# A change to a kernel

A Trainium2 kernel in raw Bass. Each change is traced through the code before it is run; then its result is given, and at the end why.

## The inputs

From the reference program:

~~~python
D_MODEL = 2048
BATCH = 1
SEQ = 256
DEPTH = 2
CHUNK = 64
N_MIXERS = 2
N_A = (DEPTH + N_MIXERS - 1) // N_MIXERS
N_B = DEPTH // N_MIXERS
NORM_EPS = 1e-6
SGU_BLOCK = 128
SGU_WIDTH = 2 * D_MODEL
SGU_GROUPS = 16
SGU_GROUP_DIM = SGU_WIDTH // SGU_GROUPS
MLA_HEADS = 16
Q_LORA_RANK = 448
KV_LORA_RANK = 512
QK_NOPE_DIM = 128
QK_ROPE_DIM = 64
V_HEAD_DIM = 128
MLA_WIDTH = MLA_HEADS * V_HEAD_DIM
ROPE_THETA = 10000.0
Q_BLOCK = 128
DEPTH_2 = 1
HG_HEADS = 8
HG_KDIM = 128
HG_VDIM = 128
HG_QF = HG_HEADS * HG_KDIM
HG_WIDTH = HG_HEADS * HG_VDIM
HG_CHUNK = 64
AT_HEADS = 16
AT_KV_HEADS = 2
AT_HEAD_DIM = 64
AT_GROUP = AT_HEADS // AT_KV_HEADS
AT_WIDTH = AT_HEADS * AT_HEAD_DIM
AT_KV_WIDTH = AT_KV_HEADS * AT_HEAD_DIM
WINDOW = 128
BLOCK = 128
D_FF = 4 * D_MODEL
EPS = 1e-6
SPLIT_SIZES = (HG_QF, HG_QF, HG_WIDTH, HG_WIDTH, AT_WIDTH, AT_KV_WIDTH, AT_KV_WIDTH, D_MODEL, D_MODEL)
D_IN = sum(SPLIT_SIZES)
_drawn_inputs = setup_inputs
def setup_inputs(seed=0):
    out = dict(first_inputs(seed))
    for name, value in second_inputs(seed + 1).items():
        if name != "x":
            out[name + "_2"] = value
    return out
def setup_inputs(seed=0):
    import zlib
    import numpy as np
    out = dict(_drawn_inputs(seed))
    spreads = {}
    factors = {'ada_b': 2.765,
     'sgu_norm_g': 5.411,
     'sgu_b_s': 4.506,
     'mla_q_norm_g': 7.779,
     'mla_kv_norm_g': 3.465,
     'q_norm_2': 3.831,
     'k_norm_2': 5.216,
     'sinks_2': 27.317}
    for name, (base, spread) in spreads.items():
        noise = np.random.default_rng([zlib.crc32(name.encode()), seed]).standard_normal(out[name].shape)
        drawn = base * np.exp(spread * noise) if base else spread * noise
        out[name] = __import__('jax').numpy.asarray(drawn.astype(out[name].dtype))
    for name, factor in factors.items():
        out[name] = (out[name] * factor).astype(out[name].dtype)
    return out
~~~

## The kernel

This version passes the check below. Parts that the changes do not touch are left out, as marked.

~~~python
from collections import namedtuple
from contextlib import ExitStack, contextmanager
import concourse.bass as bass
import numpy as np
from concourse import mybir
ALU = mybir.AluOpType
ACT = mybir.ActivationFunctionType
F32 = mybir.dt.float32
F32R = mybir.dt.float32r
BF16 = mybir.dt.bfloat16
U32 = mybir.dt.uint32
AX = mybir.AxisListType.X
P = 128
T = 2
S = 256
D = 2048
KT = D // P
W2 = 4096
NB = 512
EPS = 1e-6
# ... lines 21 to 24 left out
LAND = 96
# ... lines 26 to 28 left out
C_ID, C_TRI, C_ROPE, C_MASK, C_DIST, C_SLOPE, C_SIN, C_EVEN, C_END = 0, 128, 256, 512, 896, 1280, 1296, 1552, 1554
A_C, A_PRE, A_POST, A_MIX, A_FFN, A_KVG, A_ROWS = 0, 16, 48, 80, 96, 112, 116
B_ADA, B_BS, B_QG, B_ROWS = 0, 96, 112, 116
def constants():
# ... lines 33 to 53 left out
    def __init__(self, base=0):
        self.base, self.each, self.turn = base, 0, None
# ... lines 56 to 61 left out
        self.raw, self.chunk, self.acc, self.stg, self.tg, self.ada, self.nrm, self.dv, self.ac, self.po, self.head, self.swa, self.hg, self.sq, self.kept, self.bsq, self.sums, self.read, self.parts = self.by.values()
# ... lines 63 to 72 left out
        c.turn, c.base = None, start[k] + n_turns * c.each
# ... lines 74 to 130 left out
def ffn_plan():
# ... lines 132 to 135 left out
    for kind, c, b in FFN_UNITS:
# ... lines 137 to 141 left out
        for s in slabs:
# ... lines 143 to 145 left out
            landed[s] = LAND * times[k]
# ... lines 147 to 164 left out
def build(nc, d, out):
    ctx = ExitStack()
    with ctx:
        def sb(name, shape, dt=F32):
            return ctx.enter_context(nc.sbuf_tensor(name, shape, dt))
        def sem(name):
            return ctx.enter_context(nc.semaphore(name))
        cst = sb("cst", [P, C_END])
# ... lines 173 to 183 stand in the diff
        rows = sb("rows", [P, 272])
        ss, var, sd, rstd = (sb(k, [P, T]) for k in ("ss", "var", "sd", "rstd"))
        bss = sb("bss", [P, T, 4])
        xss = sb("xss", [P, T, 4])
        early = sb("early", [P, 1])
        cnt = sb("cnt", [P, T, 8, 6])
        agg, nmr = sb("agg", [P, 2 * T]), sb("nmr", [P, T])
        tick = sb("tick", [P, 1])
        a_hi = ctx.enter_context(nc.sbuf_tensor("a_hi", [P, KT, S], F32R, align_bytes=2 * CW))
        a_lo = ctx.enter_context(nc.sbuf_tensor("a_lo", [P, KT, S], F32R, align_bytes=2 * CW))
        hi = ctx.enter_context(nc.sbuf_tensor("hi", [P, CHUNKS, CW], F32R, align_bytes=2 * CW))
        lo = ctx.enter_context(nc.sbuf_tensor("lo", [P, CHUNKS, CW], F32R, align_bytes=2 * CW))
        x = sb("x", [P, T, D])
        v = sb("v", [P, T, W2])
        with nc.sbuf_tensor("y", [P, T, D], F32) as y:
# ... lines 199 to 201 left out
        raw = sb("raw", [P, RAWS, 2 * CW])
        stage = sb("stage", [P, T, NB])
        tf = sb("tf", [P, 2, NB])
        acc, acc_s, acc_b = sb("acc", [P, NB]), sb("acc_s", [P, NB]), sb("acc_b", [P, NB])
        with nc.sbuf_tensor("ws", [P, 16, P], F32) as ws, nc.sbuf_tensor("wt", [P, 16, P], F32) as wt, \
                nc.sbuf_tensor("gain", [P, W2], F32) as gain:
            xt = gain[:, :].rearrange("p (k s) -> p k s", k=KT)
        with ExitStack() as over:
# ... lines 210 to 224 left out
            nrm = ov("nrm", [P, 3, T, 18])
            w_nm, w_sum, w_es, w_rec = (ov(k, [P, T]) for k in ("w_nm", "w_sum", "w_es", "w_rec"))
            h_n = ov("h_n", [P, 3, T])
        b_hi = ctx.enter_context(nc.sbuf_tensor("b_hi", [P, KT, S], F32R, align_bytes=2 * CW))
        b_lo = ctx.enter_context(nc.sbuf_tensor("b_lo", [P, KT, S], F32R, align_bytes=2 * CW))
# ... lines 230 to 232 left out
        grow = v[:, 0, 0:D]
# ... lines 234 to 238 left out
        junk = stage[:, :, :].rearrange("p t n -> p (t n)").bitcast(BF16)
# ... lines 240 to 245 left out
        sums = cst[:, C_ROPE:C_SLOPE].rearrange("p (k s) -> p k s", k=4)
        first_kept, shared = acc_b[:, :], tf[:, 1, :]
        shared_12, shared_22 = acc[:, :], acc_s[:, :]
        ident = cst[:, C_ID:C_ID + P]
        tri = cst[:, C_TRI:C_TRI + P]
        ps = ctx.enter_context(nc.psum_tensor("ps", [P, 8, NB], F32))
# ... lines 252 to 259 stand in the diff
        t_turned, t_kept, t_hi, t_lo = (sem(k) for k in ("t_turned", "t_kept", "t_hi", "t_lo"))
        n_ss, n_var, n_sd, n_rstd, n_out = (sem(k) for k in ("n_ss", "n_var", "n_sd", "n_rstd", "n_out"))
        v_ready, ln_done, sp_turned, sp_kept, sp_mixed, vm_act, vm_vec = (sem(k) for k in ("v_ready", "ln_done", "sp_turned", "sp_kept", "sp_mixed", "vm_act", "vm_vec"))
        gain_cols, gate_turned, x_updated = sem("gain_cols"), sem("gate_turned"), sem("x_updated")
        dv_step, po_step = sem("dv_step"), sem("po_step")
        c_ready, kr_kept = sem("c_ready"), sem("kr_kept")
        m_qn_kept, m_kn_kept, m_v_kept, m_roped, m_scored, m_maxed, m_exped, m_turned, m_ptk, m_pv, m_rcp, m_out = (
            sem(k) for k in ("m_qn_kept", "m_kn_kept", "m_v_kept", "m_roped", "m_scored", "m_maxed", "m_exped", "m_turned", "m_ptk", "m_pv", "m_rcp", "m_out"))
        y_ready = sem("y_ready")
        q_cur, w_scored, w_maxed, w_exped, w_turned, w_ptk, w_pv, w_rcp, w_out = (
            sem(k) for k in ("q_cur", "w_scored", "w_maxed", "w_exped", "w_turned", "w_ptk", "w_pv", "w_rcp", "w_out"))
        h_in, h_fg, h_log, h_turned, h_cumk, h_diff, h_exp, h_prod, h_amm, h_am, h_ktk, h_upd, h_st, h_om, h_sq, h_v1, h_sd1, h_done = (
            sem(f"h_{k}") for k in ("in", "fg", "log", "turned", "cumk", "diff", "exp", "prod", "amm", "am", "ktk", "upd", "st", "om", "sq", "v1", "sd1", "done"))
        q_ss, q_sd, q_normed, q_turned, q_kept = (sem(k) for k in ("q_ss", "q_sd", "q_normed", "q_turned", "q_kept"))
        stored, ws_landed, ln_scaled = sem("stored"), sem("ws_landed"), sem("ln_scaled")
        vu_done = sem("vu_done")
        block_sq, gate_kept, y_gated = sem("block_sq"), sem("gate_kept"), sem("y_gated")
        gate_written, gate_landed = sem("gate_written"), sem("gate_landed")
        half_done, x_done = sem("half_done"), sem("x_done")
        xt_kept, rounded, scales, centred = sem("xt_kept"), sem("rounded"), sem("scales"), sem("centred")
        lb_diff, lb_exp, h_gn, h_kf = (sem(k) for k in ("lb_diff", "lb_exp", "h_gn", "h_kf"))
        wt_zero, h_a_zero = sem("wt_zero"), sem("h_a_zero")
        lb_ready = sem("lb_ready")
        w_mixed, x_mixed, x_mixed_hi, x_mixed_lo, p1_kept, up_relu = (
            sem(k) for k in ("w_mixed", "x_mixed", "x_mixed_hi", "x_mixed_lo", "p1_kept", "up_relu"))
        block = ctx.enter_context(nc.Block())
        def kslab(w, r, col, width=NB, kts=4):
            return w.rearrange("(k p) n -> p k n", p=P)[:, kts * r:kts * (r + 1), bass.ds(col, width)]
        def slab_read(sp, r):
            by_lo, count = LAST_READS[r]
            sp.wait_ge(lo_ready if by_lo else ada_read, count)
        def load(sp, n, *parts):
            k = n.raw.base % RAWS
            if n.raw.base >= RAWS:
                slab_read(sp, n.raw.base - RAWS)
            for place, source, adds in parts:
                sp.dma_start(place(raw[:, k, :]), source).then_inc(landed[k], adds)
            n.raw.base += 1
        def whole(kts=4, width=NB):
            return lambda s: s[:, 0:kts * width].rearrange("p (k n) -> p k n", k=kts)
        def sp_block(sp, n, w, col, k0=0, slabs=4, ada=None, half=0):
            for g in range(slabs):
                load(sp, n, (whole(), kslab(w, k0 + g, col), LAND))
                if ada is not None and g % 2:
                    load(sp, n, (whole(), kslab(ada[0], 2 * half + g // 2, ada[1]), LAND))
        def sp_pairs(sp, n, w, col, n_turns, k0=0, slabs=4, ada=None):
            for i in range(n_turns):
                for b in range(2):
                    a = None if ada is None else (ada[0], i * NB + ada[1])
                    sp_block(sp, n, w, i * (2 * NB) + (col + b * NB), k0, slabs, a, b)
# ... lines 310 to 320 stand in the diff
                (ra[A_FFN:A_FFN + 16], d["norm_ffn_2"].rearrange("a (r q) -> (a r) q", q=P)),
                (ra[A_KVG:A_KVG + 4], d["mla_kv_norm_g"].rearrange("a (r q) -> (a r) q", q=P)),
                (rb[B_ADA:B_ADA + 96], d["ada_b"].rearrange("a (r q) -> (a r) q", q=P)),
                (rb[B_BS:B_BS + 16], d["sgu_b_s"].rearrange("a g t -> (a g) t")),
                (rb[B_QG:B_QG + 4, 0:112], d["mla_q_norm_g"].rearrange("a (r q) -> (a r) q", q=112)),
            ]
# ... lines 327 to 341 stand in the diff
                    for b in range(4):
                        for g in range(4):
                            load(sp, n, (whole(), kslab(m, g, col + b * NB), LAND))
                            if g:
                                s = 3 * b + g - 1
                                sums = kslab(ada0, s, 9 * NB) if s < 4 else kslab(ada1, s % 4, (s // 4 - 1) * NB)
                                load(sp, n, (whole(), sums, LAND))
                elif j < 4:
                    sp_pairs(sp, n, m, col, 2, k0=k0, ada=(ada1, (2 * j - 2) * NB) if j else (ada0, 10 * NB))
            for b in range(4):
                for g in range(4):
                    load(sp, n, (whole(), kslab(wo, 4 + g, b * NB), LAND))
                    if g in ((1, 2) if b == 3 else (1, 3)):
                        load(sp, n, (whole(), kslab(ada1, 2 * (b % 2) + (1 if g > 1 else 0), (6 + b // 2) * NB), LAND))
            w = d["mla_w_in"][0]
            for g in range(8):
                if g < 4:
                    load(sp, n, (whole(), kslab(w, g, 448), LAND))
                else:
                    load(sp, n, (lambda s: whole()(s)[:, :, 0:448], kslab(w, g - 4, 0, 448), LAND))
            wk = w.rearrange("(k p) n -> p k n", p=P)
            load(sp, n, *((lambda s, q=q: whole(16, P)(s)[:, :, q * 32:(q + 1) * 32], wk[:, :, 960 + q // 2 * 32:992 + q // 2 * 32],
                           LAND - 48 if q == 3 else 16) for q in range(4)))
# ... lines 365 to 382 left out
            for r in range(len(chunks) // 2):
                parts = [p for e in range(2) for p in head_parts(*chunks[2 * r + e], e)]
                adds = [LAND - 16 * (len(parts) - 1)] + [16] * (len(parts) - 1)
                load(sp, n, *((place, source, add) for (place, source), add in zip(parts, adds)))
                if r % 2:
                    load(sp, n, (whole(), kslab(ada1, r // 2 % 4, (8 + r // 8) * NB), LAND))
            sp_pairs(sp, n, d["mla_w_out"][0], 0, 2)
            w = d["w_in_2"][0]
            for g in range(2):
                load(sp, n, (whole(8, 256), kslab(w, g, 5120, 256, 8), LAND))
            for b in range(2):
                sp_block(sp, n, w, 4096 + b * NB)
# ... lines 395 to 406 left out
            for slot, free, kind, c, b, s in FFN_LOADS:
# ... lines 408 to 416 left out
                sp.dma_start(to(raw[:, slot, :]), source).then_inc(landed[slot], LAND)
            o = out.rearrange("b (t p) n -> p (b t) n", p=P)
            for b in range(3):
                sp.wait_ge(stage_free, 2 + STAGED - 8 + 2 * (b + 1))
                sp.dma_start(o[:, :, b * NB:(b + 1) * NB], x[:, :, b * NB:(b + 1) * NB]).then_inc(stored, 16)
            for t, at in ((0, slice(D - NB, D)), (1, slice(D - NB, D - NB // 2))):
                sp.wait_ge(x_done, t + 1)
                sp.dma_start(o[:, t, at], x[:, t, at]).then_inc(stored, 16)
            sp.wait_ge(stored, 6 * 16)
# ... lines 426 to 457 left out
        def act_result(act, n, dst, func=ACT.Copy, aset=None, width=NB, normed=False):
            act.wait_ge(chunk_used, n.chunk.at(CHUNKS))
            if normed:
                act.wait_ge(n_rstd, n.nrm.base)
            for t in range(T):
# ... lines 463 to 466 left out
                nc.scalar.activation(to, ps[:, 2 * s + t, 0:width], func, scale=rstd[:, t:t + 1] if normed else 1.0).then_inc(acc_free, 1)
# ... lines 468 to 470 left out
        def mla_out(act, h):
            act.wait_ge(m_pv, 1 + h + 1)
            act.wait_ge(m_rcp, h + 1)
            for t in range(T):
                nc.scalar.activation(v[:, t, D + h * P:D + (h + 1) * P], ps[:, 5, t * P:(t + 1) * P], ACT.Copy,
                                     scale=m_rec[:, t:t + 1]).then_inc(m_out, 1)
# ... lines 477 to 493 left out
        def act_block_squares(act, n, src, b, waits=True):
            if waits:
                act.wait_ge(stage_free, 2 + n.stg.base)
            for t in range(T):
                act.wait_ge(block_sq, n.bsq.at(1))
                nc.scalar.activation(block_junk[:, t * NB:(t + 1) * NB], src[:, t, b * NB:(b + 1) * NB], ACT.Square,
                                     accum_out=bss[:, t, b:b + 1]).then_inc(block_sq, 1)
                n.bsq.base += 1
        def act_pairs_squared(act, n, dst, src, raws=8):
            with turns(act, n, 2, raw=raws, chunk=16, acc=4, stg=0 if dst else 4, bsq=4) as i:
                for b in range(2):
# ... lines 505 to 507 left out
                    for t in range(T):
# ... lines 509 to 513 left out
                        nc.scalar.activation(block_junk[:, t * NB:(t + 1) * NB], src[:, t, cols], ACT.Square,
                                             accum_out=bss[:, t, bass.ds(i * 2 + b, 1)]).then_inc(block_sq, 1)
                        n.bsq.base += 1
        def act_block_squared(act, n, b):
            cols = slice(b * NB, (b + 1) * NB)
            act_result(act, n, lambda t: y[:, t, cols])
            for t in range(T):
                act.wait_ge(acc_free, n.acc.at(3 + t))
                act.wait_ge(block_sq, n.bsq.at(1))
                nc.scalar.activation(gated_junk[:, t * NB:(t + 1) * NB], y[:, t, cols], ACT.Square,
                                     accum_out=bss[:, t, b:b + 1]).then_inc(block_sq, 1)
                n.bsq.base += 1
        def act_squares(act, n, src, ready=None):
            for t in range(T):
                if ready is not None:
                    act.wait_ge(x_updated, ready + t + 1)
                one = src(t)
                if n.sq.base or t:
                    act.wait_ge(n_ss, n.sq.base + t)
                nc.scalar.activation(junk[:, 0:one.shape[-1]], one, ACT.Square, accum_out=ss[:, t:t + 1]).then_inc(n_ss, 1)
            n.sq.base += 2
        def act_root(act, n):
            act.wait_ge(n_var, n.nrm.base + 1)
            if n.nrm.base:
                act.wait_ge(n_rstd, n.nrm.base)
            nc.scalar.activation(sd[:, :], var[:, :], ACT.Sqrt).then_inc(n_sd, 1)
            n.nrm.base += 1
# ... lines 541 to 558 left out
        def act_tile_root(act, n, t):
            act.wait_ge(n_var, n.nrm.base + 1)
            act.wait_ge(n_rstd, n.nrm.base)
            nc.scalar.activation(sd[:, t:t + 1], var[:, t:t + 1], ACT.Sqrt).then_inc(n_sd, 1)
            n.nrm.base += 1
        def act_tile_square(act, n, t, s):
            act.wait_ge(block_sq, n.bsq.at(1))
            act.wait_ge(n_ss, n.sq.base)
            nc.scalar.activation(tile_junk[:, 0:NB], ps[:, 2 * s + t, :], ACT.Square, accum_out=bss[:, t, 3:4]).then_inc(block_sq, 1)
            n.bsq.base += 1
        def act_x_square(act, n, t, b, updated):
            act.wait_ge(x_updated, updated)
            act.wait_ge(n_ss, n.sq.base - b % 2)
            nc.scalar.activation(tile_junk[:, b % 2 * NB:(b % 2 + 1) * NB], x[:, t, b * NB:(b + 1) * NB], ACT.Square, accum_out=xss[:, t, b:b + 1]).then_inc(n_ss, 1)
            n.sq.base += 1
        def act_pair(act, n, i, t, p, layer, rounds_only=False):
            act.wait_ge(t_turned, n.tg.base + 1)
            to = slice(t * P, (t + 1) * P)
            for e in range(0 if rounds_only else 2):
                k, bank = 2 * p + e, ps[:, 4 + i % 4, e * P:(e + 1) * P]
                if layer is None:
                    ins = nc.scalar.activation(a_hi[:, k, to], bank, ACT.Copy, scale=va[:, A_MIX + k:A_MIX + k + 1])
                else:
                    if i >= 4 and e == 0:
                        act.wait_ge(t_lo, n.tg.base - 3)
                    ins = nc.scalar.activation(turned_x[:, i % 4, e, :], bank, ACT.Identity,
                                               bias=mod[:, layer, k:k + 1], scale=hscale[:, k:k + 1])
# ... lines 586 to 593 left out
        def act_mixed_pair(act, n, up=None, between=None, late=None):
            place = FFN_PLACES[n.chunk.base]
            first = n.chunk.base
            def relu(t, second):
                one = v[:, t, up + second * NB:up + (second + 1) * NB]
                nc.scalar.activation(one, one, ACT.Relu, scale=rstd[:, t:t + 1]).then_inc(up_relu, 1)
            for s in range(PAIR):
# ... lines 601 to 608 left out
                if up is not None and s in (13, 14):
                    act.wait_ge(acc_free, n.acc.at(s - 8))
                    act.wait_ge(n_rstd, n.nrm.base)
# ... lines 612 to 619 left out
                    act.wait_ge(acc_free, done + t)
                    relu(t, 1)
            return None if up is None else second_block
        def act_sums(act, k, x_set):
            act.wait_ge(x_mixed, k)
            nc.scalar.activation(sum_hi[:, x_set, :, :], sums, ACT.Copy).then_inc(x_mixed_hi, 1)
# ... lines 626 to 638 stand in the diff
            for g in range(8):
                act.wait_ge(t_turned, g + 1)
                nc.scalar.activation(xt[:, 2 * g:2 * g + 2, :], ps[:, 3 + g % 2, :].rearrange("p (k s) -> p k s", k=2), ACT.Copy).then_inc(xt_kept, 1)
            def modulated(p):
                act.wait_ge(scales, p + 1)
                if p:
                    act.wait_ge(t_lo, 2 * p)
                for g in range(2 * p, 2 * p + 2):
                    for k in range(2 * g, 2 * g + 2):
                        ins = nc.scalar.activation(tf[:, g % 2, k % 2 * S:(k % 2 + 1) * S], xt[:, k, :], ACT.Identity,
                                                   bias=mod[:, 0, k:k + 1], scale=hscale[:, k:k + 1])
                    ins.then_inc(t_kept, 1)
                act_split(act, n, 2, a_hi[:, 4 * p:4 * p + 4, :], modulated=True, fresh=True)
            def scaled(k):
# ... lines 653 to 655 left out
                for t in range(T):
                    piece = v[:, t, g * NB:(g + 1) * NB]
                    nc.scalar.activation(piece, piece, ACT.Identity, bias=nmr[:, t:t + 1], scale=rstd[:, t:t + 1]).then_inc(ln_scaled, 1)
# ... lines 659 to 667 left out
            for p in range(PHASES):
                for j in range(PHASE_W):
# ... lines 670 to 672 left out
                    if p < 3 and j == 9:
                        modulated(p + 1)
                        if p == 2:
                            act.dma_start(gain[:, :], d["sgu_norm_g"][0].partition_broadcast(P)).then_inc(gain_landed, 16)
                    if p == 1 and j < 4:
                        place, name = [(rows[:, 0:128], "hg_norm_2"), (rows[:, 128:192], "q_norm_2"), (rows[:, 192:256], "k_norm_2"),
                                       (rows[:, 256:272], "sinks_2")][j]
                        act.dma_start(place, d[name][0].partition_broadcast(P)).then_inc(rows_landed, 16)
# ... lines 681 to 684 left out
                    if p == 3 and j:
                        gelu(j - 1)
                        if j == 9:
                            act_root(act, n)
                        if j == 11:
                            scaled(0)
            def biased(g):
                act.wait_ge(sp_mixed, 2 * SPATIAL.index(g) + 1)
                for e in range(2):
                    gg = 2 * g + e
                    ins = nc.scalar.activation(v[:, 0, gg * S:(gg + 1) * S], ps[:, 4, e * S:(e + 1) * S],
                                               ACT.Identity, bias=vb[:, B_BS + gg:B_BS + gg + 1])
# ... lines 697 to 714 left out
            for b, banks in enumerate((0, 2, 0)):
# ... lines 716 to 718 left out
                for t in range(T):
                    act.wait_ge(stage_free, n.stg.at(t + 1))
                    act.wait_ge(block_sq, n.bsq.at(1))
                    nc.scalar.activation(block_junk[:, t * NB:(t + 1) * NB], y[:, t, b * NB:(b + 1) * NB], ACT.Square,
                                         accum_out=bss[:, t, b:b + 1]).then_inc(block_sq, 1)
# ... lines 724 to 780 left out
            def exped(h):
                act.wait_ge(m_maxed, h + 1)
                for t in range(T):
                    c0, c1 = (0, P) if t == 0 else (P, 3 * P)
                    nc.scalar.activation(m_s[:, c0:c1], m_s[:, c0:c1], ACT.Exp, bias=m_max[:, t:t + 1],
                                         accum_out=m_sum[:, t:t + 1]).then_inc(m_exped, 1)
# ... lines 787 to 789 left out
            act.dma_start(lb, d["lb_logits_2"][0].partition_broadcast(P)).then_inc(rows_landed, 16)
# ... lines 791 to 876 left out
            def head_roots(k):
                h0, h1 = QK_HEADS[k]
                act.wait_ge(q_ss, k + 1)
                nc.scalar.activation(nrm[:, 1, :, h0:h1], nrm[:, 0, :, h0:h1], ACT.Sqrt).then_inc(q_sd, 1)
# ... lines 881 to 887 left out
            def mixed_turn(half, i, first=False, last=False):
                for e in range(2):
                    act_steps(act, n, 2)
                    act.wait_ge(w_maxed, n.swa.at(1))
                    for t in range(T):
                        c0, c1 = (0, P) if t == 0 else (P, 3 * P)
                        nc.scalar.activation(swa_s[:, c0:c1], swa_s[:, c0:c1], ACT.Exp, bias=w_nm[:, t:t + 1],
                                             accum_out=w_sum[:, t:t + 1]).then_inc(w_exped, 1)
                    nc.scalar.activation(w_es[:, :], w_nm[:, :], ACT.Exp,
                                         bias=rows[:, bass.ds(i * 2 + (256 + 8 * half + e), 1)]).then_inc(w_exped, 1)
# ... lines 898 to 900 left out
                    for t in range(T):
                        nc.scalar.activation(y[:, t, bass.ds(i * P + (1024 + half * 512 + e * 64), 64)],
                                             ps[:, 6, t * 64:(t + 1) * 64], ACT.Copy, scale=w_rec[:, t:t + 1]).then_inc(w_out, 1)
# ... lines 904 to 908 left out
                nc.scalar.activation(h_q[:, :, :], part(0), ACT.Silu).then_inc(h_in, 1)
                act.wait_ge(h_done, n.hg.at(1))
                nc.scalar.activation(h_gate[:, :, :], part(3), ACT.Silu).then_inc(h_in, 1)
# ... lines 912 to 920 left out
                nc.scalar.activation(h_e[:, 1, :], h_d[:, 0, :], ACT.Exp, scale=-1.0).then_inc(h_exp, 1)
                nc.scalar.activation(h_e[:, 2, :], h_cum[:, :], ACT.Exp).then_inc(h_exp, 1)
                nc.scalar.activation(h_e[:, 3, :], h_d[:, 1, :], ACT.Exp, scale=-1.0).then_inc(h_exp, 1)
# ... lines 924 to 928 left out
                for t in range(T):
                    nc.scalar.activation(h_junk[:, t, :], ps[:, 5, t * P:(t + 1) * P], ACT.Square,
                                         accum_out=h_n[:, 0, t:t + 1]).then_inc(h_sq, 1)
                act.wait_ge(h_v1, n.hg.at(1))
                nc.scalar.activation(h_n[:, 1, :], h_n[:, 0, :], ACT.Sqrt).then_inc(h_sd1, 1)
# ... lines 934 to 949 left out
            gained = lambda g: act_split(act, n, 1, b_hi[:, 2 * g:2 * g + 2, :], fresh=True,
                                         scale=lambda k: va[:, A_FFN + 2 * g + k:A_FFN + 2 * g + k + 1])
# ... lines 952 to 1041 left out
        def ada_sum(dve, n, a, out=acc, chains=(ps[:, 6, :], acc_b[:, :])):
            k = n.raw.base % RAWS
            here = LAND * (n.raw.base // RAWS + 1)
            if n.raw.turn is not None:
                here = n.raw.turn * (LAND // RAWS * n.raw.each) + here
            dve.wait_ge(landed[k], here)
            for j in range(4):
                w, c = raw[:, k, j * NB:(j + 1) * NB], cond[:, 4 * a + j:4 * a + j + 1]
                to = chains[j % 2]
                if a or j >= 2:
                    dve.wait_ge(ada_read, n.read.at(-1))
                    ins = nc.vector.scalar_tensor_tensor(out=out[:, :] if a == j == 3 else to, in0=w, scalar=c, in1=to, op0=ALU.mult, op1=ALU.add)
                else:
                    if n.sums.base:
                        dve.wait_ge(ada_acc, n.sums.at())
                    ins = nc.vector.tensor_scalar(to, w, c, None, ALU.mult)
                ins.then_inc(ada_read, 1)
                n.read.base += 1
            if a == 3:
                dve.wait_ge(ada_read, n.read.at())
                nc.vector.tensor_tensor(out[:, :], chains[0], out[:, :], ALU.add).then_inc(ada_acc, 1)
                n.sums.base += 1
            n.raw.base += 1
# ... lines 1065 to 1091 left out
        def dve_root(dve, n, width):
            nc.vector.tensor_scalar(var[:, :], ss[:, :], 1.0 / width, EPS, ALU.mult, ALU.add).then_inc(n_var, 1)
            dve.wait_ge(n_sd, n.nrm.base + 1)
            nc.vector.reciprocal(rstd[:, :], sd[:, :]).then_inc(n_rstd, 1)
            n.nrm.base += 1
            dve.wait_ge(n_rstd, n.nrm.base)
        def dve_norm(dve, n, width):
            n.sq.base += 2
            dve.wait_ge(n_ss, n.sq.base)
# ... lines 1101 to 1151 left out
        def norm_x(dve, n):
            dve_norm(dve, n, D)
            for t in range(T):
                nc.vector.tensor_scalar(y[:, t, :], x[:, t, :], rstd[:, t:t + 1], None, ALU.mult).then_inc(n_out, 1)
# ... lines 1156 to 1176 left out
        def dve_tile_ss(dve, n, t, squares):
            then(dve, n, nc.vector.tensor_reduce(ss[:, t:t + 1], squares[:, t:t + 1, :], AX, ALU.add))
            nc.vector.tensor_scalar(var[:, t:t + 1], ss[:, t:t + 1], 1.0 / D, EPS, ALU.mult, ALU.add).then_inc(n_var, 1)
        def dve_tile_rstd(dve, n, t):
            dve.wait_ge(n_sd, n.nrm.base + 1)
            nc.vector.reciprocal(rstd[:, t:t + 1], sd[:, t:t + 1]).then_inc(n_rstd, 1)
            n.nrm.base += 1
            dve.wait_ge(n_rstd, n.nrm.base)
# ... lines 1185 to 1192 left out
        def dve_x_normal(dve, t, b):
            at = slice(b * NB, (b + 1) * NB)
            nc.vector.tensor_scalar(y[:, t, at], x[:, t, at], rstd[:, t:t + 1], None, ALU.mult).then_inc(n_out, 1)
# ... lines 1196 to 1203 left out
        def dve_pair(dve, n, i, t, p, layer):
            dve.wait_ge(t_hi, n.tg.base + 1)
            to = slice(t * P, (t + 1) * P)
            if layer is None:
                for e in range(2):
                    k = 2 * p + e
                    ins = nc.vector.scalar_tensor_tensor(out=a_lo[:, k, to], in0=ps[:, 4 + i % 4, e * P:(e + 1) * P],
                                                         scalar=va[:, A_MIX + k:A_MIX + k + 1], in1=a_hi[:, k, to].bitcast(F32),
# ... lines 1212 to 1260 left out
        def keep_gate(dve, layer):
            dve.wait_ge(gate_turned, layer + 1)
            nc.vector.tensor_copy(gate_t[:, :], ps[0:KT, 6 + layer, 0:P]).then_inc(gate_kept, 1)
        def gate_cols(dve, n, layer):
            nc.vector.tensor_tensor(gpost[:, :], mod[:, layer, 32:48], va[:, A_POST + 16 * layer:A_POST + 16 * layer + 16],
                                    ALU.mult).then_inc(gain_cols, 1)
# ... lines 1267 to 1287 stand in the diff
            ada_sum(dve, n, 3, acc_s, early)
            def modulated(p):
                dve.wait_ge(ada_kept, 1 + n.ada.base)
                k4, c4 = slice(4 * p, 4 * p + 4), slice(16 + 4 * p, 20 + 4 * p)
                nc.vector.tensor_tensor(mod[:, 0, k4], mod[:, 0, k4], vb[:, B_ADA + 4 * p:B_ADA + 4 * p + 4], ALU.add)
                then(dve, n, nc.vector.tensor_tensor(mod[:, 0, c4], mod[:, 0, c4], vb[:, B_ADA + 16 + 4 * p:B_ADA + 20 + 4 * p], ALU.add))
                nc.vector.scalar_tensor_tensor(out=hscale[:, k4], in0=mod[:, 0, c4], scalar=1.0,
                                               in1=va[:, A_PRE + 4 * p:A_PRE + 4 * p + 4], op0=ALU.add, op1=ALU.mult).then_inc(scales, 1)
# ... lines 1296 to 1306 left out
            def phase_sum(m):
                j = m % PHASE_W
                if m < FIRST and j < (PHASE_A if m < FIRST - PHASE_W else LAST_A):
                    ada_sum(dve, n, j % 4, (acc, acc_s)[j // 4], early)
# ... lines 1311 to 1317 left out
            for p in range(PHASES):
                for j in range(PHASE_W):
# ... lines 1320 to 1342 left out
                    if p == 3 and j == 9:
# ... lines 1344 to 1347 left out
                        nc.vector.tensor_scalar(var[:, :], agg[:, :].rearrange("p (t k) -> p t k", k=2)[:, :, 1], 1.0, EPS, ALU.mult, ALU.add).then_inc(n_var, 1)
                    if p == 3 and j == 10:
                        dve.wait_ge(n_sd, n.nrm.base + 1)
                        nc.vector.reciprocal(rstd[:, :], sd[:, :]).then_inc(n_rstd, 1)
                        n.nrm.base += 1
                        dve.wait_ge(n_rstd, n.nrm.base)
                        nc.vector.scalar_tensor_tensor(out=nmr[:, :], in0=agg[:, :].rearrange("p (t k) -> p t k", k=2)[:, :, 0], scalar=-1.0,
                                                       in1=rstd[:, :], op0=ALU.mult, op1=ALU.mult).then_inc(centred, 1)
# ... lines 1356 to 1422 left out
            dve.wait_ge(n_ss, n.sq.base)
# ... lines 1424 to 1448 left out
            n.sq.base += 4
            dve.wait_ge(n_ss, n.sq.base)
# ... lines 1451 to 1460 left out
            cq = [v[:, t, D:D + 448] for t in range(T)]
            ckv = [v[:, t, D + 448:D + 960] for t in range(T)]
# ... lines 1463 to 1465 left out
            for t in range(T):
                nc.vector.tensor_scalar(ckv[t], ckv[t], rstd[:, t:t + 1], None, ALU.mult).then_inc(c_ready, 1)
            dve_steps(dve, n, 6)
            dve_split(dve, n, 2, b_hi[:, 4:8, :], b_lo[:, 4:8, :], scale=lambda k: va[:, A_KVG + k:A_KVG + k + 1])
# ... lines 1470 to 1473 left out
            for t in range(T):
                nc.vector.tensor_scalar(cq[t], cq[t], rstd[:, t:t + 1], None, ALU.mult).then_inc(c_ready, 1)
            dve_steps(dve, n, 1)
            def rotate(bank, c0, to, signal):
                first, second, sin = slice(0, 64), slice(64, P), slice(C_SIN, C_SIN + S)
                nc.vector.tensor_tensor(m_t, ps[:, bank, c0:c0 + S], cst[:, C_ROPE:C_ROPE + S], ALU.mult)
                nc.vector.tensor_tensor(m_t2[first], ps[second, bank, c0:c0 + S], cst[second, sin], ALU.mult)
                then(dve, n, nc.vector.tensor_tensor(m_t2[second], ps[first, bank, c0:c0 + S], cst[first, sin], ALU.mult))
                nc.vector.tensor_tensor(to, m_t, m_t2, ALU.add).then_inc(signal, 1)
            def keys_rotated():
                rotate(6, 0, m_kr, kr_kept)
                dve.wait_ge(kr_kept, 1)
                nc.vector.tensor_scalar(m_kr_odd, m_kr, cst[:, C_EVEN + 1:C_EVEN + 2], None, ALU.mult).then_inc(kr_kept, 1)
                nc.vector.tensor_scalar(m_kr, m_kr, cst[:, C_EVEN:C_EVEN + 1], None, ALU.mult).then_inc(kr_kept, 1)
            def masked(h):
                dve.wait_ge(m_scored, h + 1)
                then(dve, n, nc.vector.scalar_tensor_tensor(out=m_s, in0=ps[:, 6, 0:384], scalar=MLA_SCALE,
                     in1=cst[:, C_MASK:C_MASK + 384], op0=ALU.mult, op1=ALU.add))
# ... lines 1492 to 1494 left out
            def turned(h):
                dve.wait_ge(m_exped, 2 * (h + 1))
                nc.vector.reciprocal(m_rec, m_sum).then_inc(m_rcp, 1)
                dve.wait_ge(m_turned, h + 1)
                nc.vector.tensor_copy(m_pt, ps[:, 7, 0:384]).then_inc(m_ptk, 1)
            def ada_due():
                done = n.chunk.base + AHEAD - HEADS_C
# ... lines 1502 to 1507 stand in the diff
            dve_steps(dve, n, 1)
            ada_due()
            dve_split(dve, n, 2, b_hi, b_lo, 112, scale=lambda k: vb[0:112, B_QG + k:B_QG + k + 1])
            for k in range(4):
                dve_steps(dve, n, 1)
# ... lines 1513 to 1570 left out
            dve.wait_ge(rows_landed, 80)
# ... lines 1572 to 1599 left out
            dve.wait_ge(n_ss, n.sq.base)
# ... lines 1601 to 1621 left out
            dve.wait_ge(n_ss, n.sq.base)
# ... lines 1623 to 1633 left out
            def head_squares(k, evicted=None):
                h0, h1 = QK_HEADS[k]
                dve.wait_ge(acc_free, n.acc.base + 4 if evicted is None else evicted)
                sq = v[:, :, W2 - NB:W2 - NB + 64 * (h1 - h0)]
# ... lines 1638 to 1641 left out
                nc.vector.tensor_scalar(nrm[:, 0, :, h0:h1], nrm[:, 0, :, h0:h1], 1.0 / 64, EPS, ALU.mult, ALU.add).then_inc(q_ss, 1)
# ... lines 1643 to 1688 left out
            def mixed_turn(half, i, first=False, last=False):
                for e in range(2):
# ... lines 1691 to 1702 left out
                    nc.vector.reciprocal(w_rec[:, :], w_sum[:, :]).then_inc(w_rcp, 1)
# ... lines 1704 to 1737 left out
                nc.vector.tensor_scalar(h_n[:, 0, :], h_n[:, 0, :], 1.0 / P, EPS, ALU.mult, ALU.add).then_inc(h_v1, 1)
# ... lines 1739 to 1762 left out
            gained = lambda g: dve_split(dve, n, 1, b_hi[:, 2 * g:2 * g + 2, :], b_lo[:, 2 * g:2 * g + 2, :],
                                         scale=lambda k: va[:, A_FFN + 2 * g + k:A_FFN + 2 * g + k + 1])
# ... lines 1765 to 1790 left out
            for c in range(4):
                for p in range(2):
# ... lines 1793 to 1795 left out
                    dve_mixed_pair(dve, n, c % 2 * D + p * 2 * NB, between)
# ... lines 1797 to 1807 left out
            for t, c0, c1 in ((0, 0, NB), (1, 0, NB // 2), (1, NB // 2, NB)):
# ... lines 1809 to 1812 left out
                at = slice(D - NB + c0, D - NB + c1)
# ... lines 1814 to 1828 left out
        def _(pool):
            n = Counts()
            pool.sem_inc(chunk_used, CHUNKS)
            pool.sem_inc(acc_free, 4)
            pool.sem_inc(stage_free, 2)
            for first in (ada_kept, m_pv, h_done, w_scored):
                pool.sem_inc(first, 1)
            pool.sem_inc(m_out, 2)
            pool.sem_inc(block_sq, 2)
# ... lines 1838 to 1844 stand in the diff
                g = SPATIAL[k]
                for t in range(T):
# ... lines 1847 to 1853 stand in the diff
                pool.wait_ge(quarters_ready, k - 1)
                tt(quarter, quarter, ident[:, 32 * k:32 * k + 32], ALU.add).then_inc(quarters_ready, 1)
            pool.wait_ge(quarters_ready, 3)
            for k in (1, 2, 3):
                ins = nc.gpsimd.tensor_copy(quarters[:, 32 * k:32 * k + 32], quarter)
            ins.then_inc(quarters_ready, 1)
            n.acc.base = 2 * PHASE_W
            for p in range(1, PHASES):
                for j in range(PHASE_W):
                    place = lambda t: v[:, t, j * NB:(j + 1) * NB] if j < 8 else y[:, t, (j - 8) * NB:(j - 7) * NB]
                    pool_take(pool, n, lambda t: tt(place(t), place(t), stage[:, t, :], ALU.add))
                    if p == 3 and j == 10:
                        pool.wait_ge(gain_landed, 16)
# ... lines 1867 to 1880 left out
            for k in range(2):
                pool_pairs(pool, n, 2, lambda t, at: tt(v[:, t, at(D)], v[:, t, at(D)], stage[:, t, :], ALU.mult))
# ... lines 1883 to 1902 left out
            for g in range(4):
                pool.wait_ge(acc_free, n.acc.at(6))
                pool.wait_ge(m_out, 2 + 8 * (g + 1))
                for t in range(T):
                    o = v[:, t, D + g * NB:D + (g + 1) * NB]
# ... lines 1908 to 2051 left out
        def pe_ada(pe, n, acc=acc, bank=7, at=0, summed=None):
# ... lines 2053 to 2077 left out
        def pe_group(pe, n, src, g, sem, count, bank=4):
            pe.wait_ge(sem, count)
# ... lines 2080 to 2085 left out
        def pe_blocks_turning(pe, n, x2, src, ready, stays=False):
            for b in range(4):
                def group(e, b=b):
# ... lines 2089 to 2092 left out
                    for e2 in range(2):
                        for t in range(T):
                            ins = nc.tensor.transpose(ps[:, 4 + n.tg.base % 2, e2 * S + t * P:e2 * S + (t + 1) * P], src(t, 2 * g + e2), ident)
# ... lines 2096 to 2124 left out
        def pe_pair(pe, n, i, t, p, normal, free, freed):
# ... lines 2126 to 2128 left out
            for e in range(2):
                k = 2 * p + e
                ins = nc.tensor.transpose(ps[:, 4 + i % 4, e * P:(e + 1) * P], y[:, t, k * P:(k + 1) * P], ident)
            ins.then_inc(t_turned, 1)
            n.tg.base += 1
        def pe_gate_turned(pe, layer):
            pe.wait_ge(gain_cols, layer + 1)
            if layer:
                pe.wait_ge(gate_kept, layer)
            nc.tensor.transpose(ps[0:KT, 6 + layer, 0:P], gpost[:, :], ident).then_inc(gate_turned, 1)
        def cols(buf, k0=0):
            return lambda t, k: buf[:, t, k0 + k * P:k0 + (k + 1) * P]
        @block.tensor
        def _(pe):
# ... lines 2143 to 2149 stand in the diff
            pe.wait_ge(n_out, 2)
            for g in range(8):
                if g >= 2:
                    pe.wait_ge(xt_kept, g - 1)
                for k in range(2 * g, 2 * g + 2):
                    for t in range(T):
                        ins = nc.tensor.transpose(ps[:, 3 + g % 2, k % 2 * S + t * P:k % 2 * S + (t + 1) * P], y[:, t, k * P:(k + 1) * P], ident)
                ins.then_inc(t_turned, 1)
            def unread(bank, k):
                for _ in range(k):
                    mm(ps[:, bank, 0:P], ident, ident, start=True, stop=True)
# ... lines 2161 to 2164 left out
            for p in range(PHASES):
# ... lines 2166 to 2168 left out
                for j in range(PHASE_W):
# ... lines 2170 to 2172 left out
                    if p == 1 and j % 2 == 0 and j < 8:
# ... lines 2174 to 2178 left out
                        for e in range(4):
                            ins = nc.tensor.transpose(ps[:, 4, e * P:(e + 1) * P], ws[:, 4 * q + e, :], ident)
# ... lines 2181 to 2199 left out
            pe_blocks_turning(pe, n, B, cols(v, D), PARTIAL + 16, stays=True)
# ... lines 2201 to 2388 left out
            def mixed_turn(half, last=False):
# ... lines 2390 to 2395 left out
                def w_turn():
                    pe.wait_ge(w_exped, 3 * n.swa.at() + 2)
                    for k in range(3):
                        ins = nc.tensor.transpose(ps[:, 5, k * P:(k + 1) * P], swa_s[:, k * P:(k + 1) * P], ident)
# ... lines 2400 to 2410 left out
                def h_turns():
# ... lines 2412 to 2414 left out
                    for a, c0 in ((h_q, 0), (h_k, S)):
                        for t in range(T):
                            nc.tensor.transpose(ps[:, 4, c0 + t * P:c0 + (t + 1) * P], a[:, t, :], ident)
# ... lines 2418 to 2420 left out
                def h_pairs():
# ... lines 2422 to 2425 left out
                    for t in range(T):
                        ins = nc.tensor.transpose(ps[:, 7, t * P:(t + 1) * P], h_e[:, 3, t * P:(t + 1) * P], ident)
# ... lines 2428 to 2441 left out
                            mm(o, h_a[:, t, 64 * j:64 * j + 64], h_v[:, t, :], start=True, stop=(c == 0))
                            if c:
                                ins = mm(o, h_cum[:, 64 * c:64 * c + 64], h_s[:, c - 1, :], start=False, stop=True)
                    ins.then_inc(h_om, 1)
                extra = {1: h_turns, 3: h_pairs, 4: h_states, 5: h_outputs}
                if last:
# ... lines 2448 to 2453 stand in the diff
            heads_turned(3, 5)
            with turns(pe, n, 3, chunk=16, acc=4, swa=2, hg=1):
                mixed_turn(1)
            heads0 = n.tg.base
            mixed_turn(1, True)
            def attention_turned(g):
# ... lines 2460 to 2482 left out
            ffn = lambda c: lambda t, k: v[:, t, c % 2 * D + k * P:c % 2 * D + (k + 1) * P]
            def hidden(c, ready, g):
                pe.wait_ge(stage_free, 2 + BEFORE_FFN + ready + 2 * (g // 2 + 1))
                pe.wait_ge(t_lo, n.tg.base - 1)
                for e in range(2):
                    for t in range(T):
                        ins = nc.tensor.transpose(ps[:, 4 + n.tg.base % 2, e * S + t * P:e * S + (t + 1) * P], ffn(c)(t, 2 * g + e), ident)
# ... lines 2490 to 2507 left out
INPUTS = ["x", "c", "ada_w", "ada_b", "pre_g", "post_g", "sgu_w_in", "sgu_norm_g", "sgu_w_s", "sgu_b_s", "sgu_w_out",
# ... lines 2509 to 2525 left out
~~~

## The check

Each version is built for the chip and then run in the instruction-level simulator with its race detector on. The run must end, and the outputs must be finite and agree with the reference within bounds. A version can fail by a data race, a semaphore race, a deadlock, NaN or inf, wrong values, a read of memory that it has not written, or a refusal by the build. The simulator fills memory that was never written with NaN and refuses most reads of bytes that still belong to an earlier tile.

## Change 1, to the kernel above

~~~diff
--- before.py
+++ after.py
@@ -173,11 +173,13 @@
         va, vb = sb("va", [P, A_ROWS]), sb("vb", [P, B_ROWS])
         mod = sb("mod", [P, 2, 48])
         cond = sb("cond", [P, KT])
+        c_rows = sb("c_rows", [KT, P])
         hscale = sb("hscale", [P, KT])
         gpost = sb("gpost", [P, KT])
         gate_t = sb("gate_t", [KT, P])
         gate_out = nc.dram_tensor("gate_out", (2, KT, P), F32, kind="Internal").ap()
         ones = sb("ones", [P, 1])
+        eps = sb("eps", [P, 1])
         acc_t = sb("acc_t", [P, 16, 32])
         parts = sb("parts", [P, 15 * 16])
         quarters = sb("quarters", [P, P])
@@ -252,8 +254,10 @@
         landed = [sem(f"raw_landed{k}") for k in range(RAWS)]
         hi_ready, lo_ready, chunk_used = (sem(k) for k in ("hi_ready", "lo_ready", "chunk_used"))
         acc_free, stage_free = sem("acc_free"), sem("stage_free")
-        small_landed, x_landed, gain_landed, rows_landed = (sem(k) for k in ("small_landed", "x_landed", "gain_landed", "rows_landed"))
+        small_landed, gain_landed, rows_landed = (sem(k) for k in ("small_landed", "gain_landed", "rows_landed"))
+        x_landed = [sem(f"x_landed{t}") for t in range(T)]
         set_up = sem("set_up")
+        c_landed, c_turned, cst_landed = sem("c_landed"), sem("c_turned"), sem("cst_landed")
         vec_turned, vec_kept, cond_ready = sem("vec_turned"), sem("vec_kept"), sem("cond_ready")
         ada_read, ada_acc, ada_summed, ada_kept = sem("ada_read"), sem("ada_acc"), sem("ada_summed"), sem("ada_kept")
         acc_turned, ada_parted, quarters_ready = sem("acc_turned"), sem("ada_parted"), sem("quarters_ready")
@@ -310,11 +314,16 @@
         @block.sync
         def _(sp):
             n = Counts()
+            sp.dma_start(c_rows[:, :], d["c"].rearrange("a (r q) -> (a r) q", q=P)).then_inc(c_landed, 16)
+            sp.dma_start(ident, d["constants"][:, C_ID:C_ID + P]).then_inc(c_landed, 16)
+            ada0, ada1 = d["ada_w"][0], d["ada_w"][1]
+            for a in range(4):
+                load(sp, n, (whole(), kslab(ada0, a, 0), LAND))
+                if 1 <= a <= T:
+                    sp.dma_start(x[:, a - 1, :], d["x"][0, (a - 1) * P:a * P, :]).then_inc(x_landed[a - 1], 16)
             sp.wait_ge(set_up, 2)
-            sp.dma_start(cst[:, :], d["constants"]).then_inc(small_landed, 16)
             ra, rb = tf[:, 0, 0:P], tf[:, 0, P:2 * P]
             small = [
-                (ra[A_C:A_C + 16], d["c"].rearrange("a (r q) -> (a r) q", q=P)),
                 (ra[A_PRE:A_PRE + 32], d["pre_g"].rearrange("a (r q) -> (a r) q", q=P)),
                 (ra[A_POST:A_POST + 32], d["post_g"].rearrange("a (r q) -> (a r) q", q=P)),
                 (ra[A_MIX:A_MIX + 16], d["norm_mix_2"].rearrange("a (r q) -> (a r) q", q=P)),
@@ -327,15 +336,16 @@
             for place, source in small:
                 sp.dma_start(place, source).then_inc(small_landed, 16)
             w = d["sgu_w_in"][0]
-            ada0, ada1 = d["ada_w"][0], d["ada_w"][1]
-            for a in range(8):
-                load(sp, n, (whole(), kslab(ada0, a % 4, a // 4 * 4 * NB), LAND))
+            for a in range(4):
+                load(sp, n, (whole(), kslab(ada0, a, 4 * NB), LAND))
             for p in range(PHASES):
                 for j in range(PHASE_W):
                     load(sp, n, (whole(), kslab(w, p, W2 + j * NB if j < 8 else (j - 8) * NB), LAND))
                     if j < (PHASE_A if p < 3 else LAST_A):
                         col = p + 1 + j // 4 * 4 if p < 3 else 8
                         load(sp, n, (whole(), kslab(ada0, j % 4, col * NB), LAND))
+                    if p == 0 and j == 2:
+                        sp.dma_start(cst[:, C_TRI:C_END], d["constants"][:, C_TRI:C_END]).then_inc(cst_landed, 16)
             wo = d["sgu_w_out"][0]
             for j, (m, col, k0) in enumerate(((w, 2 * W2, 0), (w, D, 0), (w, 2 * W2 + D, 0), (wo, 0, 0), (wo, 0, 4))):
                 if j == 1:
@@ -626,13 +636,18 @@
         @block.scalar
         def _(act):
             n = Counts()
+            act.wait_ge(c_turned, 1)
+            nc.scalar.activation(cond[:, :], ps[:, 7, 0:KT], ACT.Silu).then_inc(cond_ready, 1)
             for t in range(T):
-                act.dma_start(x[:, t, :], d["x"][0, t * P:(t + 1) * P, :]).then_inc(x_landed, 16)
-            act.wait_ge(vec_kept, 1)
-            nc.scalar.activation(cond[:, :], va[:, A_C:A_C + KT], ACT.Silu).then_inc(cond_ready, 1)
-            act.wait_ge(x_landed, 32)
-            act_squares(act, n, lambda t: x[:, t, :])
-            act_root(act, n)
+                act.wait_ge(x_landed[t], 16)
+                if t:
+                    act.wait_ge(n_ss, t)
+                nc.scalar.activation(junk, x[:, t, :], ACT.Square, accum_out=ss[:, t:t + 1]).then_inc(n_ss, 1)
+            n.sq.base += 2
+            act.wait_ge(n_ss, n.sq.base)
+            act.wait_ge(set_up, 3)
+            nc.scalar.activation(sd[:, :], ss[:, :], ACT.Sqrt, scale=1.0 / D, bias=eps[:, :]).then_inc(n_sd, 1)
+            n.nrm.base += 1
             act.wait_ge(n_rstd, n.nrm.base)
             for t in range(T):
                 nc.scalar.activation(y[:, t, :], x[:, t, :], ACT.Copy, scale=rstd[:, t:t + 1]).then_inc(n_out, 1)
@@ -1267,21 +1282,18 @@
         @block.vector
         def _(dve):
             n = Counts()
+            dve.wait_ge(cond_ready, 1)
+            early = (ps[:, 6, :], ps[:, 5, :])
+            ada_sum(dve, n, 0, acc, early)
+            for a in range(4):
+                ada_sum(dve, n, a, acc, early)
+            n.sq.base += 2
+            dve.wait_ge(n_sd, n.nrm.base + 1)
+            nc.vector.reciprocal(rstd[:, :], sd[:, :]).then_inc(n_rstd, 1)
+            n.nrm.base += 1
             dve.wait_ge(vec_turned, 1)
             nc.vector.tensor_copy(va[:, :], ps[:, 4, 0:A_ROWS]).then_inc(vec_kept, 1)
             nc.vector.tensor_copy(vb[:, :], ps[:, 4, P:P + B_ROWS]).then_inc(vec_kept, 1)
-            dve.wait_ge(cond_ready, 1)
-            early = (ps[:, 6, :], ps[:, 5, :])
-            ada_sum(dve, n, 0, acc, early)
-            n.sq.base += 2
-            dve.wait_ge(n_ss, n.sq.base)
-            nc.vector.tensor_scalar(var[:, :], ss[:, :], 1.0 / D, EPS, ALU.mult, ALU.add).then_inc(n_var, 1)
-            ada_sum(dve, n, 1, acc, early)
-            dve.wait_ge(n_sd, n.nrm.base + 1)
-            nc.vector.reciprocal(rstd[:, :], sd[:, :]).then_inc(n_rstd, 1)
-            n.nrm.base += 1
-            ada_sum(dve, n, 2, acc, early)
-            ada_sum(dve, n, 3, acc, early)
             for a in range(3):
                 ada_sum(dve, n, a, acc_s, early)
             ada_keep(dve, n, 0, 0)
@@ -1502,6 +1514,7 @@
                 if done % 4 == 0:
                     ada_sum(dve, n, done // 4 % 4 - 1 if done % 16 else 3, acc, (acc_s[:, :], acc_b[:, :]))
             dve.wait_ge(chunk_used, n.chunk.base + CHUNKS)
+            dve.wait_ge(cst_landed, 16)
             keys_rotated()
             dve_steps(dve, n, 1)
             ada_due()
@@ -1838,7 +1851,9 @@
             pool.sem_inc(w_out, 2)
             nc.gpsimd.memset(tf[:, :, :], 0.0).then_inc(set_up, 1)
             nc.gpsimd.memset(ones[:, :], 1.0).then_inc(set_up, 1)
-            pool.wait_ge(set_up, 2)
+            nc.gpsimd.memset(eps[:, :], EPS).then_inc(set_up, 1)
+            pool.sem_inc(n_var, 1)
+            pool.wait_ge(set_up, 3)
             nc.gpsimd.memset(wt[64:128, :, 0:64], 0.0).then_inc(wt_zero, 1)
             pool.wait_ge(wt_zero, 1)
             def gained(k):
@@ -1847,7 +1862,7 @@
                     pool.wait_ge(ln_scaled, 2 * k + t + 1)
                     piece = v[:, t, g * NB:(g + 1) * NB]
                     tt(piece, piece, gain[:, g * NB:(g + 1) * NB], ALU.mult).then_inc(ln_done, 1)
-            pool.wait_ge(small_landed, 160)
+            pool.wait_ge(c_landed, 32)
             quarter = quarters[:, 0:32]
             tt(quarter, ident[:, 0:32], ident[:, 32:64], ALU.add).then_inc(quarters_ready, 1)
             for k in (2, 3):
@@ -2143,7 +2158,9 @@
             n = Counts()
             mm = nc.tensor.matmul
             A, B = (a_hi, a_lo), (b_hi, b_lo)
-            pe.wait_ge(small_landed, 160)
+            pe.wait_ge(c_landed, 32)
+            nc.tensor.transpose(ps[:, 7, 0:KT], c_rows[:, :], cst[0:KT, C_ID:C_ID + KT]).then_inc(c_turned, 1)
+            pe.wait_ge(small_landed, 128)
             nc.tensor.transpose(ps[:, 4, 0:A_ROWS], tf[0:A_ROWS, 0, 0:P], cst[0:A_ROWS, C_ID:C_ID + A_ROWS])
             nc.tensor.transpose(ps[:, 4, P:P + B_ROWS], tf[0:B_ROWS, 0, P:2 * P], cst[0:B_ROWS, C_ID:C_ID + B_ROWS]).then_inc(vec_turned, 1)
             pe.wait_ge(vec_kept, 2)
@@ -2448,6 +2465,7 @@
                     extra[6] = all_heads_turned
                 pe_block(pe, n, A, extra=extra)
                 n.hg.base += 1
+            pe.wait_ge(cst_landed, 16)
             mixed_turn(0)
             with turns(pe, n, 3, chunk=16, acc=4, swa=2, hg=1):
                 mixed_turn(0)
~~~

### Trace

1. The diff in order.
 - New tiles `c_rows` [16,128] and `eps` [128,1].
 - `x_landed` becomes a list of two; `c_landed`, `c_turned`, `cst_landed` are new.
 - SP now loads c, `ident`, four ada slabs and both halves of x first, then eight small rows (c dropped), then four more ada slabs. The rest of `cst` comes in phase 0 at j == 2.
 - ACT computes `cond` from `ps[:, 7, 0:KT]`, squares x per half, and roots with `scale=1.0 / D, bias=eps`.
 - DVE starts with ada sums, then the reciprocal, then `va` and `vb`.
 - DVE waits `cst_landed` before `keys_rotated`, PE before `mixed_turn(0)`.
 - Pool sets `eps`, adds 1 to `n_var`, waits `set_up` 3 and `c_landed` 32.
 - PE transposes `c_rows` into bank 7 and waits `small_landed` 128.

2. The c path. Two DMAs add 16 each to `c_landed`, so 32 means that both landed in full, as the Trainium skill's DMA page requires. PE's input is `c_rows` [16,128] with the 16 by 16 corner of `ident`, giving [128,16] in bank 7. ACT waits `c_turned` 1 before reading it. Every byte has its writer, and the operands are legal.

3. Small rows. The list now holds PRE, POST, MIX, FFN, KVG, ADA, BS and QG, which is 8 × 16 = 128. The wait matches. Rows 0 to 15 of `ra` come from the memset zeros. SP waits `set_up` 2 with three memsets now adding to it. Could the `eps` memset count as one of the two? Pool completes its queue as FIFO per the skill, and `tf` and `ones` come first, so 2 means those two.

4. The root. ACT waits `n_ss` 2 and `set_up` 3, computes sqrt(ss/D + eps), and raises `n_sd` to 1. DVE waits `n_sd` 1. Pool's `n_var` increment replaces the removed one, so a later `act_root` with `n.nrm.base` 1 waits for 2 as before. The counts close.

5. Late constants. The DMA writes columns from 128 up, while the early readers use `ident`, columns 0 to 127. Printed readers of the rope, sine and mask columns on DVE follow its `cst_landed` wait. Any Pool reader would be in left-out lines.

6. The DVE opening. The removed block called `ada_sum` with a = 0, 1, 2, 3 into `acc`. The added block reads:
 `ada_sum(dve, n, 0, acc, early)`
 `for a in range(4):`
 `ada_sum(dve, n, a, acc, early)`
 That is a = 0, 0, 1, 2, 3: five calls. The next lines still make three with `acc_s`, and `ada_sum(dve, n, 3, acc_s, early)` follows. The total is nine. SP loads 4 + 4 = 8 ada slabs before the phases. Does something absorb the ninth? `n.raw.base += 1` runs in every call, and no line sets it back.

7. Call 1 by hand, a = 0, slot 0. It waits `landed[0]` 96. j0 writes bank 6 and j1 writes bank 5, with no wait. At j2 the read count is 2, `at(-1)` gives 1, so j0 is done; it reads and writes bank 6. At j3 the wait is for 2, so j1 is done; it reads and writes bank 5. `ada_read` will reach 4. Since a is not 3, no `ada_acc` follows and `n.sums.base` stays 0.

8. Call 2, a = 0 again, slot 1. It waits `landed[1]` 96, raised by a DMA that has no link with DVE. j0: `if n.sums.base:` is false, so there is no wait on `ada_acc`, and `if a or j >= 2` is false, so none on `ada_read`. `nc.vector.tensor_scalar(to, w, c, None, ALU.mult)` writes bank 6. The last DVE wait on `ada_read` was for 2; j2 of call 1, which writes bank 6, is increment 3. j1 writes bank 5 against j3 of call 1, increment 4, equally unawaited.

9. Does queue order close this? The skill's Vector page says its DRAIN gives a start-to-start gap, not a data-visibility fence. The code treats rewrites by one engine as needing waits: `if t: act.wait_ge(n_ss, t)` before `junk` is written again, and the `ada_acc` wait in `ada_sum` itself. In the old sequence the first a = 0 call had no predecessor, and each later a = 0 call followed a finished sum. The repeated call is the one place where neither holds, so two writes to banks 6 and 5 stand unordered.

10. Values. Call 2 restarts both chains, so slab 0 is discarded. Slab 1 is multiplied by the c columns of slab 0, slab 2 by those of slab 1, slab 3 by those of slab 2, and slab 4, from column 4·NB, by those of slab 3. The modulation is wrong even if the race were harmless.

11. Slot reuse. The ninth call takes raw slab 8, which SP filled with `kslab(w, 0, W2)`. `ada_read` then stands at 36, where eight slabs should leave 32. SP's `slab_read` thresholds follow the load plan at four reads per ada slab, so from then on SP may refill a slab four reads early. This adds possible races on `raw`, and DVE stays one slab off. Whether its last wait would hang depends on lines left out.

12. Ranking. The unordered rewrites of banks 6 and 5 come in the first DVE instructions, on every schedule. The wrong modulation follows a few calls later, and the refill races after that. The forecast is a data race found first, with wrong values as the second candidate if writes of one engine were taken as ordered.

Verdict before the run: it fails with a data race (chance of passing: 3 in 100).

### Result

The version failed with a data race.

~~~text
RaceCondition: Single-core race (core 0)
WRITE(ps) without proper synchronization with prior op WRITE(ps) which is DVE instruction #3, but this WRITE is only synchronized with DVE instructions through #2.
Prior Instruction I-5563 : DVE TensorScalarPtr wait:S[ada_read]>=1 out=[dt.float32@ps_set+3072:[[4096, 128], [1, 512]]] in=[dt.float32@raw_set+1024:[[8192, 128], [1, 512]], dt.float32@cond_set+2:[[16, 128], [1, 1]], dt.float32@ps_set+3072:[[4096, 128], [1, 512]]] op0=AluOpType.mult reverse0=False op1=AluOpType.add reverse1=False apply_transpose=False is_tensor_scalar_addr=False is_scalar_tensor_tensor=True is_tensor_tensor_scan=False negate_second_output=False  update:S[ada_read]++1
Current Instruction I-5567 : DVE TensorScalarPtr wait:S[raw_landed1]>=96 out=[dt.float32@ps_set+3072:[[4096, 128], [1, 512]]] in=[dt.float32@raw_set+2048:[[8192, 128], [1, 512]], dt.float32@cond_set:[[16, 128], [1, 1]]] op0=AluOpType.mult reverse0=False op1=AluOpType.bypass reverse1=False apply_transpose=False is_tensor_scalar_addr=False is_scalar_tensor_tensor=False is_tensor_tensor_scan=False negate_second_output=False  update:S[ada_read]++1
~~~

## Trying a fix

Steps 6 and 8 found it. Prior I-5563, DVE #3, waiting `ada_read` 1, is j2 of call 1; current I-5567, waiting `raw_landed1` 96, is j0 of the repeated a = 0 call, both writing bank 6. The repair must leave one call per slab, so the extra line goes.

~~~diff
--- before.py
+++ after.py
@@ -1285,5 +1285,4 @@
             dve.wait_ge(cond_ready, 1)
             early = (ps[:, 6, :], ps[:, 5, :])
-            ada_sum(dve, n, 0, acc, early)
             for a in range(4):
                 ada_sum(dve, n, a, acc, early)
~~~

Four calls into `acc` and four into `acc_s` match the eight slabs loaded before the phases. Each a = 0 call after the first waits on `ada_acc`, so banks 6 and 5 are rewritten in order, and slabs meet their own columns of `cond`. The remaining risk is a second fault that the first hid, such as a left-out reader of the late constants or the third `set_up` increment. Steps 3 to 5 make this a small risk. Chance of passing: 90 in 100.

The patched version passed the check.

The run confirms that the check passes with eight sums for the eight slabs loaded before the phases; the patched version was not run on a chip. The patch cures the fault: it removes the surplus call and adds no wait, so the reordered opening of the change stays whole and nothing is given up. A wait in front of the repeated call would have quieted the race and left nine sums.

## Why change 1 failed

The deciding rule is in the message: a rewrite must be synchronized with the prior write, even when both are DVE instructions.

Before the change, the first a = 0 call had nothing in front of it, and the next one, into `acc_s`, waited `ada_acc` after a finished sum. The two guards that `ada_sum` skips were therefore never needed where they were skipped.

Whether these two writes could land out of order on a chip was not tried. A chip would be harmed regardless (not run): slab 0 is discarded and slabs 1 to 4 meet the wrong c columns.

The trace in hindsight. Steps 7 and 8 decided it, and they hold: the awaited count stops short of both last writes of the first call, and both guards are false in the repeated one.

The counts that bear on it hold on recounting: 8 × 16 = 128 for the small rows, five calls plus three plus one = nine, and 9 × 4 = 36 reads against 32.

Step 5 leaves Pool readers to left-out lines. Step 11's early refills and lasting offset rest on the unprinted `LAST_READS` and phase lines; they are not run. The pass of the patched version settles the simulator side of the doubts in steps 3 and 5. The second fault, step 10's shifted slabs, is absent there: its eight calls match the eight slabs.

To carry over. When a straight sequence of calls is folded into a loop, count the calls against the loads, and check that the first-trip case, which skips the waits, still runs only where nothing that it must follow precedes it, or where another wait orders it.
